# A change to a kernel

A Trainium2 kernel in raw Bass. Each change is traced through the code before it is run; then its result is given, and at the end why.

## The inputs

From the reference program:

~~~python
D_MODEL = 1024
BATCH = 1
SEQ = 512
DEPTH = 1
HEAD_DIM = 64
A_Q_HEADS = 8
A_KV_HEADS = 2
B_Q_HEADS = 8
B_KV_HEADS = 2
A_Q = A_Q_HEADS * HEAD_DIM
A_KV = A_KV_HEADS * HEAD_DIM
B_Q = B_Q_HEADS * HEAD_DIM
B_KV = B_KV_HEADS * HEAD_DIM
IN_COLS = A_Q + 2 * A_KV + B_Q + 2 * B_KV + 2 * D_MODEL
Q_BLOCK = 128
WINDOW = 128
GRID_W = 64
ROPE_THETA = 10000.0
N_EXPERTS = 32
TOP_K = 4
D_FF = 1024
SWIGLU_LIMIT = 7.0
SWIGLU_ALPHA = 1.702
MOE_BLOCK = 128
EPS = 1e-6
NEG_INF = -1e30
kernel_name = "hybrid_gated_gqa_window_sink_moe_encoder"
_drawn_inputs = setup_inputs
def setup_inputs(seed: int = 0) -> dict:
    key = jax.random.key(seed)
    ks = jax.random.split(key, 20)
    f32 = jnp.float32
    nrm = lambda k, shape: jax.random.normal(k, shape, dtype=f32)
    L, D, E, F = DEPTH, D_MODEL, N_EXPERTS, D_FF
    return {
        "x": nrm(ks[0], (BATCH, SEQ, D)),
        "g_mix": 1.0 + 0.02 * nrm(ks[1], (L, D)),
        "w_in": nrm(ks[2], (L, D, IN_COLS)) * D ** -0.5,
        "qa_norm": 1.0 + 0.02 * nrm(ks[3], (L, HEAD_DIM)),
        "ka_norm": 1.0 + 0.02 * nrm(ks[4], (L, HEAD_DIM)),
        "sink_b": 0.5 * nrm(ks[5], (L, B_Q_HEADS)),
        "w_branch_a": nrm(ks[6], (L, A_Q, D)) * A_Q ** -0.5,
        "w_branch_b": nrm(ks[7], (L, B_Q, D)) * B_Q ** -0.5,
        "w_out": nrm(ks[8], (L, D, D)) * D ** -0.5,
        "g_ffn": 1.0 + 0.02 * nrm(ks[9], (L, D)),
        "w_router": nrm(ks[10], (L, D, E)) * D ** -0.5,
        "b_router": 0.01 * nrm(ks[11], (L, E)),
        "w_gate_up": nrm(ks[12], (L, E, D, 2 * F)) * D ** -0.5,
        "b_gate_up": 0.01 * nrm(ks[13], (L, E, 2 * F)),
        "w_down": nrm(ks[14], (L, E, F, D)) * F ** -0.5,
        "b_down": 0.01 * nrm(ks[15], (L, E, D)),
        "g_final": 1.0 + 0.02 * nrm(ks[16], (D,)),
    }
def setup_inputs(seed=0):
    import zlib
    import numpy as np
    out = dict(_drawn_inputs(seed))
    spreads = {}
    factors = {'g_mix': 3.598,
     'qa_norm': 6.707,
     'ka_norm': 8.0,
     'sink_b': 64.0,
     'b_gate_up': 28.463,
     'b_down': 33.095,
     'g_final': 8.153,
     'g_ffn': 3.299,
     'b_router': 4.682}
    for name, (base, spread) in spreads.items():
        noise = np.random.default_rng([zlib.crc32(name.encode()), seed]).standard_normal(out[name].shape)
        drawn = base * np.exp(spread * noise) if base else spread * noise
        out[name] = __import__('jax').numpy.asarray(drawn.astype(out[name].dtype))
    for name, factor in factors.items():
        out[name] = (out[name] * factor).astype(out[name].dtype)
    return out
~~~

## The kernel

This version passes the check below. Parts that the changes do not touch are left out, as marked.

~~~python
import numpy as np
import concourse.bass as bass
from concourse import mybir
from contextlib import ExitStack
SEQ, D, HD = 512, 1024, 64
NT, KD = SEQ // 128, D // 128
E, FF, TOPK = 32, 1024, 4
CAP = 128
PASSES = -(-SEQ // CAP)
EPS = 1e-6
# ... lines 11 to 17 stand in the diff
    ALU, ACT, AX = mybir.AluOpType, mybir.ActivationFunctionType, mybir.AxisListType
    NEG = -1e30
    JOBS = 16
    SCALE = HD ** -0.5
    ctx = ExitStack()
    with ctx:
        def sb(name, shape, dt=F32):
            return ctx.enter_context(nc.sbuf_tensor(name, shape, dt))
        def sem(name):
            return ctx.enter_context(nc.semaphore(name))
        ARENA = (nc.sbuf_usable_end - 196 * 1024) // 32 * 32
        def at(name, kib, shape, dt=F32):
            return nc.alloc_sbuf_tensor_at(name, shape, dt, offset=ARENA + int(kib * 1024))
        raw = at("raw", 0, [128, NIN, SLOT])
        gT = at("gates_T", 32, [128, 16, SEQ])
        zeros = at("zeros", 32, [CAP, D])
        split = at("split", 64, [128, NIN_SPLIT, 2, SLOT], F32R)
        g16 = at("g16", 96, [16, 128])
        wr = at("w_router", 98, [128, KD, E])
        gffn = at("g_ffn_rows", 100, [128, D])
        hT = at("hT", 112, [128, 2, KD, SEQ], F32R)
# ... lines 39 to 57 left out
        mT, mT_lo = at("merged_T", 160, [128, KD, SEQ]), at("merged_T_lo", 160, [128, KD, SEQ], F32R)
        mT_hi_t = [at(f"merged_T_hi{m}", (120, 176)[m], [128, KD // 2, SEQ], F32R) for m in range(2)]
        mT_hi = [mT_hi_t[k // 4][:, k % 4, :] for k in range(KD)]
# ... lines 61 to 67 left out
        h2T = at("h2T", 80, [128, 2, KD, 128])
# ... lines 69 to 76 left out
        XT = at("XT", 96, [128, 2, KD, CAP], F32R)
        hidT = at("hidT", 136, [128, 2, KD, CAP], F32R)
# ... lines 79 to 82 left out
        bd = at("b_down_rows", 104, [E, D])
        gateT = at("gate_T", 108, [E, SEQ])
# ... lines 85 to 92 left out
        xg, hid, ysb, sg = xg_t[:, :], hid_t[:, :], ysb_t[:, :], sg_t[:, :]
# ... lines 94 to 101 left out
        iota_all = sb("iota_all", [128, (PASSES + 1) * CAP])
# ... lines 103 to 107 left out
        feats = sb("feats", [128, NT, E, 5], BF16)
# ... lines 109 to 113 left out
        posx = shared[:, 0:128].rearrange("p (c e) -> p c e", e=E)
        ex = shared[:, 128:256].rearrange("p (c e) -> p c e", e=E)
# ... lines 116 to 118 left out
        brt = sb("brt", [128, E])
        gcol = sb("gcol", [128, KD])
        eps = sb("eps", [128, 1])
        warm = sb("warm", [128, 1])
# ... lines 123 to 128 left out
        lg = sb("lg", [128, NT, E])
        m8 = sb("m8", [128, 8])
        m8x = sb("m8x", [128, 8])
        repl = sb("repl", [128, E])
        mask = sb("mask", [128, NT, E], BF16)
# ... lines 134 to 138 left out
        items_i = sb("items_i", [128, 3], I32)
# ... lines 140 to 143 left out
        gates = sb("gates", [CAP, 4])
        gate_c = sb("gate_c", [CAP, 1])
        assert nc.sbuf_base <= ARENA
        ps = ctx.enter_context(nc.psum_tensor("ps", [128, 8, 512], F32))
# ... lines 148 to 217 left out
        wout_ps = sem("wout_ps")
        x1_ready = sem("x1_ready")
# ... lines 220 to 228 left out
        ex_done = sem("ex_done")
        mask_ready = sem("mask_ready")
        pos_ps = sem("pos_ps")
        hot_ready = sem("hot_ready")
        items_ready = sem("items_ready")
        row_g_in = sem("row_g_in")
        row_u_in = sem("row_u_in")
        spread_g = sem("spread_g")
        spread_u = sem("spread_u")
        gate_seeded = sem("gate_seeded")
        up_seeded = sem("up_seeded")
        bits_set = sem("bits_set")
        onehot_ready = sem("onehot_ready")
        idx_done = sem("idx_done")
        idx_ready = sem("idx_ready")
        gates_set = sem("gates_set")
        gathered = sem("gathered")
        scattered = sem("scattered")
        xt_ps = sem("xt_ps")
# ... lines 248 to 254 stand in the diff
        gate_ready = sem("gate_ready")
        hid_ready = sem("hid_ready")
        hidT_ps = sem("hidT_ps")
        hidT_hi = sem("hidT_hi")
        hidT_lo = sem("hidT_lo")
        y_ready = sem("y_ready")
        bd_in = sem("bd_in")
        gateT_ps = sem("gateT_ps")
        gateT_out = sem("gateT_out")
        place_ready = sem("place_ready")
        placeT_ps = sem("placeT_ps")
        placeT_out = sem("placeT_out")
        y_top = sem("y_top")
        y_rest = sem("y_rest")
        sums_ps = sem("sums_ps")
        sums_ready = sem("sums_ready")
        acc_in = [sem(f"acc_in{c}") for c in range(NT)]
        gfin_in = sem("gfin_in")
        fsq_done = sem("fsq_done")
# ... lines 274 to 295 left out
        def load_rows(sp, n, e):
            sp.wait_ge(spread_g, n)
            sp.dma_start(bias_rows[32:33, :], b_gate_up[0, bass.ds(e, 1), 0:FF]).then_inc(row_g_in, 16)
            sp.wait_ge(spread_u, n)
            sp.dma_start(bias_rows[64:65, :], b_gate_up[0, bass.ds(e, 1), FF:2 * FF]).then_inc(row_u_in, 16)
# ... lines 301 to 305 left out
        def hi_slot(c, nxt=True, first=False):
            if first:
# ... lines 308 to 310 left out
        ENDS = (0, 1, 3, 2)
# ... lines 312 to 340 left out
        def _(sp):
# ... lines 342 to 371 left out
            sp.wait_ge(branch_ps, KD // 2)
            load_wo(0)
            load_wo(1)
            sp.wait_ge(merged, KD // 2)
            load_wo(3)
            load_expert(sp, 0, 0)
            sp.wait_ge(merged, KD)
# ... lines 379 to 381 left out
            sp.wait_ge(branch_ps, KD)
# ... lines 383 to 395 left out
            sp.wait_ge(items_ready, 1)
            last_item = sp.value_load(items_i[0:1, 1:2], min_val=E - 1, max_val=E * PASSES - 1)
# ... lines 398 to 401 left out
            with sp.Fori(1, last_item) as i:
                for c in range(4):
                    sp.wait_ge(ex_used, 12 * i + c - 1)
                    load_expert(sp, c, (i + 1) % E)
                for c in range(8, 12):
                    sp.wait_ge(ex_used, 12 * i + c - 5)
                    load_expert(sp, c, i % E)
                load_rows(sp, i + 2, (i + 2) % E)
                for c in range(4, 8):
                    sp.wait_ge(ex_used, 12 * i + c + 3)
                    load_expert(sp, c, (i + 1) % E)
            for c in range(8, 12):
                sp.wait_ge(ex_used, 12 * last_item + c - 5)
                load_expert(sp, c, last_item % E)
            sp.wait_ge(row_g_in, 16 * last_item + 32)
            sp.wait_ge(row_u_in, 16 * last_item + 32)
            sp.wait_ge(scattered, last_item * 16)
# ... lines 419 to 431 left out
        def _(pool):
            g = nc.gpsimd
            g.memset(eps[:, :], EPS).then_inc(first_consts, 1)
# ... lines 435 to 460 left out
            g.iota(feats[:, :, :, 0:1], pattern=[[128, NT], [0, E], [0, 1]], base=-256, channel_multiplier=1,
# ... lines 462 to 527 left out
            g.iota(iota_all[:, :], pattern=[[1, (PASSES + 1) * CAP]], base=0, channel_multiplier=0,
# ... lines 529 to 537 left out
            def gather(col):
                g.indirect_dma_start(out=xg, out_offset=None, in_=h2buf,
                                     in_offset=bass.IndirectOffsetOnAxis(ap=idx[:, col:col + 1], axis=0),
# ... lines 541 to 558 left out
            pool.wait_ge(items_ready, 1)
            items = pool.value_load(items_i[0:1, 0:1], min_val=E, max_val=E * PASSES)
            lead = pool.value_load(items_i[0:1, 2:3], min_val=E - 4, max_val=E * PASSES - 4)
# ... lines 562 to 572 left out
            def scatter(n, u):
                pool.wait_ge(y_ready, n + 2)
                pool.sem_inc(pool_past, 1)
                g.indirect_dma_start(out=acc, out_offset=bass.IndirectOffsetOnAxis(ap=idx[:, u:u + 1], axis=0),
# ... lines 577 to 592 left out
            first = fin[:, ENDS[0], :]
            pool.wait_ge(inv_ready, 1)
            g.tensor_scalar(first, first, rstd[:, ENDS[0]:ENDS[0] + 1], None, ALU.mult).then_inc(scaled, 1)
            pool.wait_ge(scaled, 1)
            g.tensor_tensor(first, first, gfin, ALU.mult).then_inc(out_pool, 1)
        @block.scalar
        def _(act):
# ... lines 600 to 602 left out
            a.activation(warm[:, :], eps[:, :], ACT.Sqrt)
            def mix_root(c):
# ... lines 605 to 607 left out
                a.activation(ss[:, c:c + 1], ss[:, c:c + 1], ACT.Sqrt, bias=eps[:, 0:1],
                             scale=1.0 / D).then_inc(rt_done, 1)
            def top_part(n, kk):
                cols = slice(kk * 512, kk * 512 + 512)
                k = n % 2 * 4 + kk
                return a.activation(split[:, n % NIN_SPLIT, 0, cols], raw[:, n % NIN, cols], ACT.Copy,
                                    scale=gcol[:, k:k + 1])
# ... lines 615 to 634 left out
            def hT_round(c):
                act.wait_ge(hT_ps, c + 1)
                a.activation(hT[:, 0, :, c * 128:(c + 1) * 128],
                             ps[:, 4 + c % 2 * 2:6 + c % 2 * 2, :].rearrange("p t (k n) -> p (t k) n", n=128),
                             ACT.Copy).then_inc(hT_hi, 1)
# ... lines 640 to 656 left out
            act.dma_start(brt[:, :], b_router[0:1, :].to_broadcast([128, E])).then_inc(consts_in, 16)
            def project_out(n):
# ... lines 659 to 661 left out
                if grp >= 3:
                    a.activation(gT[:, n - 12, :], src, ACT.Sigmoid if grp < 6 else ACT.Copy).then_inc(proj_out, 1)
                    return
                if grp == 0:
                    a.activation(qk[:, c, 0:8, 0, :], src.rearrange("p (h n) -> p h n", n=HD),
                                 ACT.Copy).then_inc(proj_out, 1)
# ... lines 668 to 672 left out
                a.activation(qk[:, c, q_at:q_at + 4, 0, :], q.rearrange("p (h n) -> p h n", n=HD), ACT.Copy)
                a.activation(qk[:, c, k_at:k_at + 2, 0, :], kv[:, 0:128].rearrange("p (h n) -> p h n", n=HD), ACT.Copy)
                a.activation(v_sb[:, c, v_at:v_at + 128], kv[:, 128:256], ACT.Copy).then_inc(proj_out, 1)
            def head_root(c):
                act.wait_ge(hs_ready, c + 1)
                a.activation(hs[:, c, :], hs[:, c, :], ACT.Sqrt, bias=eps[:, 0:1],
                             scale=1.0 / HD).then_inc(hrt_done, 1)
            def qk_round(c):
                act.wait_ge(rope_done, c + 1)
                heads = qk[:, c, :, :, :].rearrange("p (b h) two n -> p b h two n", b=2)
                a.activation(heads[:, :, 0:8, 1, :].bitcast(F32R), heads[:, :, 0:8, 0, :], ACT.Copy).then_inc(qk_top, 1)
            def k_round(g):
                act.wait_ge(turn_ps, turn["k", g] + 1)
                a.activation(k_hi[g % 2][:, :], ps[:, 3, :], ACT.Copy).then_inc(k_top, 1)
            def branch_hi(n):
                m = n % NIN
                act.wait_ge(chunk_in[m], 16 * (n // NIN + 1))
                a.activation(br_hi[m][:, :], raw[:, m, :], ACT.Copy).then_inc(br_hi_done, 1)
# ... lines 691 to 699 left out
            def pT_round(i):
# ... lines 701 to 703 left out
                a.activation(pT_hi[:, kb, lo:hi], ps[:, 4 + i % 2, lo:hi], ACT.Copy).then_inc(pT_top, 1)
            def halves_out(j):
# ... lines 706 to 711 left out
                a.activation(pvs[:, j % 2, :], ps[:, 6 + j % 2, :], ACT.Copy).then_inc(pv_out, 1)
            def oT_round(p):
                act.wait_ge(turn_out, turn["r", p] + 1)
                o, hi = (oTa, oTa_hi) if p < 4 else (oTb, oTb_hi)
                a.activation(hi[:, p % 4, :], o[:, p % 4, :], ACT.Copy).then_inc(oT_hi, 1)
            act.wait_ge(xn_ready, NT)
            act.wait_ge(hT_ps, NT)
            for grp in range(6):
                if grp == 1:
                    act.wait_ge(pool_consts, 1)
                    a.activation(ones_r[:, :], onesb[:, :], ACT.Copy).then_inc(attn_consts, 1)
                    act.wait_ge(consts_in, 80)
                    a.activation(sink_r[:, 0, :], sink[:, :], ACT.Copy).then_inc(sink_top, 1)
# ... lines 725 to 743 left out
            a.activation(warm[:, :], eps[:, :], ACT.Exp)
            branch_hi(IN_CHUNKS)
            a.activation(ident_r[:, :], ident[:, :], ACT.Copy).then_inc(attn_consts, 1)
            a.activation(band_r[:, :], band[:, :], ACT.Copy).then_inc(attn_consts, 1)
# ... lines 748 to 756 left out
            def v_round(m):
                a.activation(v_st[:, :, 2 * m:2 * m + 2, 0:64],
                             v_sb[:, :, 128 * m:128 * m + 128].rearrange("p c (g n) -> p c g n", n=HD),
                             ACT.Copy).then_inc(v_hi, 1)
# ... lines 761 to 774 left out
            a.activation(gT[:, 12:16, :], gT[:, 12:16, :], ACT.Sigmoid).then_inc(gates_late, 1)
            def wo_split_hi(j):
                act.wait_ge(wo_in[j], 16)
                a.activation(wo_hi[j][:, :], wo[j][:, :], ACT.Copy).then_inc(wo_hi_done, 1)
            for c in range(KD):
                act.wait_ge(merged, c + 1)
                a.activation(mT_hi[c], mT[:, c, :], ACT.Copy).then_inc(mT_hi_done, 1)
                if c in (4, 5):
                    wo_split_hi(c - 4)
            act.wait_ge(branch_ps, KD)
            wo_split_hi(2)
            wo_split_hi(3)
            def h2T_half(c):
# ... lines 788 to 790 left out
                a.activation(h2T[:, c % 2, 0:4, :], ps[:, 0, :].rearrange("p (k n) -> p k n", n=128),
                             ACT.Copy).then_inc(h2T_a, 1)
            def ex_split_hi(i, c, nxt=True):
                act.wait_ge(expert_in[c], (i + 1) * 16)
                act.wait_ge(ex_used, (order(i, c, nxt) if c >= 4 else order(i - 1, c, nxt)) - 3)
                a.activation(chunk_hi[hi_slot(c, nxt)][:, :], chunk[c][:, :], ACT.Copy).then_inc(ex_hi, 1)
            def first_split_hi(c):
                act.wait_ge(expert_in[c], 16)
                a.activation(chunk_hi[hi_slot(c, first=c < 4)][:, :], chunk[c][:, :], ACT.Copy).then_inc(ex_hi, 1)
            act_v = acc[0:SEQ, :].rearrange("(c p) n -> c p n", p=128)
            h2_v = h2buf[0:SEQ, :].rearrange("(c p) n -> c p n", p=128)
            def root(c):
# ... lines 803 to 805 left out
                a.activation(ss[:, c:c + 1], ss[:, c:c + 1], ACT.Sqrt, bias=eps[:, 0:1],
                             scale=1.0 / D).then_inc(rt2_done, 1)
# ... lines 808 to 822 left out
            act.wait_ge(branch_ps, KD)
# ... lines 824 to 826 left out
            a.activation(warm[:, :], eps[:, :], ACT.Exp)
# ... lines 828 to 836 left out
            def index_parts(n, col):
                act.wait_ge(idx_done, n + 1)
                if not isinstance(n, int) or n:
                    act.wait_ge(idx_ready, n)
                a.activation(f5[:, :], idx_ps, ACT.Copy).then_inc(f5_ready, 1)
                act.wait_ge(f5_ready, n + 1)
                a.activation(s1[:, :], f5[:, 1:2], ACT.Identity, bias=idle_row[0:CAP, 0:1],
                             scale=idle_neg[0:CAP, 0:1]).then_inc(part_ready, 1)
                a.activation(s2[:, :], f5[:, 2:3], ACT.Identity, bias=f5[:, 3:4]).then_inc(part_ready, 1)
                act.wait_ge(part_ready, 2 * n + 2)
                a.activation(gates[:, col], f5[:, 4:5], ACT.Identity, bias=s2[:, 0:1]).then_inc(gates_set, 1)
            def index_rows(n, col):
                act.wait_ge(part_ready, 2 * n + 2)
                a.activation(idx[:, col], f5[:, 0:1], ACT.Identity, bias=s1[:, 0:1]).then_inc(idx_ready, 1)
            def index(n, col):
                index_parts(n, col)
                index_rows(n, col)
            def rows_hi(n, half):
                act.wait_ge(xt_ps, n)
                a.activation(XT[:, 0, 4 * half:4 * half + 4, :].rearrange("p k n -> p (k n)"),
                             ps[:, 6 + half, 0:4 * CAP], ACT.Copy).then_inc(xt_hi, 1)
            def hidden_hi(n):
                act.wait_ge(hidT_ps, n)
                a.activation(hidT[:, 0, :, :].rearrange("p (t k) n -> p t (k n)", t=2), ps[:, 6:8, 0:4 * CAP],
                             ACT.Copy).then_inc(hidT_hi, 1)
            def seed_gate(n):
                act.wait_ge(spread_g, n + 1)
# ... lines 864 to 870 stand in the diff
                act.wait_ge(spread_u, n + 1)
                if isinstance(n, int) and n == 0:
                    act.wait_ge(bits_set, 2)
                else:
                    act.wait_ge(clip_ready, n)
                a.activation(ps[0:CAP, 2:4, :].rearrange("p t n -> p (t n)"), bias_all[:, 1, :], ACT.Identity,
                             bias=one[:, 0:1]).then_inc(up_seeded, 1)
            first_split_hi(3)
            seed_gate(0)
            rows_hi(1, 0)
            rows_hi(1, 1)
            act.wait_ge(gateT_ps, 1)
            a.activation(gateT[:, :], ps[0:E, 3, :], ACT.Copy).then_inc(gateT_out, 1)
            index(0, slice(0, 1))
            act.wait_ge(idx_ready, 1)
            act.wait_ge(gates_set, 1)
            index(1, slice(1, 2))
            act.wait_ge(rows_stored, 2 * NT * 16)
            first_split_hi(4)
            seed_up(0)
            act.wait_ge(gates_set, 2)
            act.wait_ge(idx_ready, 2)
            index(2, slice(2, 3))
# ... lines 894 to 911 stand in the diff
                             scale=gate_c[:, 0:1]).then_inc(y_ready, 1)
            def act_item(i, nxt, before=True):
                if nxt:
                    ex_split_hi(i + 1, 0)
                    ex_split_hi(i + 1, 1)
                if before:
                    rows_out(i - 1, 12 * i + 6)
                if nxt:
                    seed_gate(i + 1)
                    ex_split_hi(i + 1, 2)
                    rows_hi(i + 2, 0)
                    ex_split_hi(i + 1, 3)
                ex_split_hi(i, 8, nxt)
                if not nxt:
                    act.wait_ge(placeT_ps, 1)
                    a.activation(placeT[:, :, :], ps[0:CAP, 6, :].rearrange("p (c n) -> p c n", n=128),
                                 ACT.Copy).then_inc(placeT_out, 1)
                if nxt:
                    act.wait_ge(ex_used, 12 * i + 10)
                    rows_hi(i + 2, 1)
                ex_split_hi(i, 9, nxt)
                if nxt:
                    index_parts(i + 3, bass.ds((i + 3) % 4, 1))
                ex_split_hi(i, 10, nxt)
                hidden_hi(i + 1)
                if nxt:
                    seed_up(i + 1)
                ex_split_hi(i, 11, nxt)
                if nxt:
# ... lines 941 to 950 stand in the diff
            with act.Fori(1, last_item) as i:
                act_item(i, True)
# ... lines 953 to 959 stand in the diff
                a.activation(y_hi[:, t * 512:(t + 1) * 512], ps[0:CAP, 4 + t, :], ACT.Copy,
                             scale=gate_c[:, 0:1]).then_inc(y_top, 1)
            a.activation(warm[:, :], eps[:, :], ACT.Sqrt)
            for n, c in enumerate(ENDS):
                act.wait_ge(sums_ready, n + 1)
                a.activation(fin_sq[:, c, :], fin[:, c, :], ACT.Square, accum_out=ss[:, c:c + 1]).then_inc(fsq_done, 1)
                act.wait_ge(fsq_done, n + 1)
                a.activation(ss[:, c:c + 1], ss[:, c:c + 1], ACT.Sqrt, bias=eps[:, 0:1],
                             scale=1.0 / D).then_inc(frt_done, 1)
        @block.vector
        def _(dve):
            v = nc.vector
            steps = [0]
            def link(ins):
                steps[0] += 1
                ins.then_inc(dve_step, 1)
                dve.wait_ge(dve_step, steps[0])
            def rest_part(n, kk):
                cols = slice(kk * 512, kk * 512 + 512)
                k = n % 2 * 4 + kk
                return v.scalar_tensor_tensor(out=split[:, n % NIN_SPLIT, 1, cols], in0=raw[:, n % NIN, cols],
                                              scalar=gcol[:, k:k + 1],
                                              in1=split[:, n % NIN_SPLIT, 0, cols].bitcast(F32), op0=ALU.mult,
# ... lines 983 to 997 left out
            def mix_norm(c):
                dve.wait_ge(rt_done, c + 1)
                link(v.reciprocal(rstd[:, c:c + 1], ss[:, c:c + 1]))
                v.tensor_scalar(xn[:, c, :], xs[:, c, :], rstd[:, c:c + 1], None, ALU.mult).then_inc(xn_ready, 1)
# ... lines 1002 to 1008 left out
            v.tensor_copy(gcol[:, :], ps[:, 7, 0:KD]).then_inc(gcol_ready, 1)
# ... lines 1010 to 1028 left out
            link(v.tensor_scalar(sink_2[:, :, :], top, ident[:, 0:1], None, ALU.mult))
            v.scalar_tensor_tensor(out=sink_2[:, :, :], in0=rest, scalar=ident[:, 1:2],
                                   in1=sink_2[:, :, :].bitcast(F32), op0=ALU.mult, op1=ALU.add).then_inc(attn_consts, 1)
            for c in range(NT):
# ... lines 1033 to 1039 left out
                link(v.tensor_tensor(sq, qa, qa, ALU.mult))
# ... lines 1041 to 1043 left out
                link(v.tensor_tensor(qa, qa, hs[:, c, :].unsqueeze(2).to_broadcast([128, 10, HD]), ALU.mult))
                v.tensor_tensor(qa[:, 0:8, :], qa[:, 0:8, :],
                                gains[:, 0:1, :].to_broadcast([128, 8, HD]), ALU.mult)
                link(v.tensor_tensor(qa[:, 8:10, :], qa[:, 8:10, :],
                                     gains[:, 1:2, :].to_broadcast([128, 2, HD]), ALU.mult))
                last = None
                for br in range(2):
# ... lines 1051 to 1056 left out
                    v.tensor_tensor(t1, x1, sin, ALU.mult)
                    link(v.tensor_tensor(t2, x2, sin, ALU.mult))
                    v.tensor_tensor(x1, x1, cos, ALU.mult)
                    link(v.tensor_tensor(x2, x2, cos, ALU.mult))
# ... lines 1061 to 1075 left out
            def q_out(j):
                dve.wait_ge(turn_ps, turn["q", j] + 1)
                v.tensor_scalar(q_st[j % 4][:, :], ps[:, 3, :], SCALE, None, ALU.mult).then_inc(turn_out, 1)
            def scale_out(p):
# ... lines 1080 to 1086 left out
                v.tensor_tensor(o, o, ps[:, 3, :], ALU.mult).then_inc(turn_out, 1)
# ... lines 1088 to 1132 left out
            for c in range(KD):
# ... lines 1134 to 1139 left out
                v.tensor_tensor(mT[:, c, :], gT[:, c, :], ps[:, b, :], ALU.mult)
                link(v.tensor_tensor(mtmp[:, c % 2, :], gT[:, 8 + c, :], ps[:, b + 1, :], ALU.mult))
# ... lines 1142 to 1154 left out
            def norm(c):
# ... lines 1156 to 1159 left out
                v.scalar_tensor_tensor(out=xn2[c], in0=xs[:, c, :], scalar=rstd[:, c:c + 1], in1=gffn[:, :],
                                       op0=ALU.mult, op1=ALU.mult).then_inc(xn2_ready, 1)
# ... lines 1162 to 1167 left out
            def choose(c):
                dve.wait_ge(logits_ps, c + 1)
                link(v.tensor_tensor(lg[:, c, :], ps[:, 2 + c % 2, c * E:(c + 1) * E], brt[:, :], ALU.add))
# ... lines 1171 to 1173 left out
                v.tensor_scalar(negl[:, c:c + 1], m8[:, 0:1], -1.0, None, ALU.mult).then_inc(lg_ready, 1)
# ... lines 1175 to 1178 left out
            def softmax(c0, c1):
# ... lines 1180 to 1182 left out
                link(v.tensor_tensor(exs, exs, mask[:, c0:c1, :], ALU.mult))
                link(v.tensor_reduce(total, exs, AX.X, ALU.add))
                link(v.reciprocal(total, total))
                link(v.tensor_tensor(exs, exs, total.unsqueeze(2).to_broadcast([128, c1 - c0, E]), ALU.mult))
# ... lines 1187 to 1190 left out
            def ex_split_lo(i, c, nxt=True, first=False):
                at = c if first else order(i, c, nxt) if c >= 4 else order(i - 1, c, nxt)
                dve.wait_ge(ex_hi, at + 1)
                v.tensor_tensor(chunk_lo[c][:, :], chunk[c][:, :], chunk_hi[hi_slot(c, nxt, first)][:, :].bitcast(F32),
                                ALU.subtract).then_inc(ex_lo, 1)
# ... lines 1196 to 1204 left out
            residual(6)
            choose(0)
            h2_out(1)
            ex_split_lo(0, 0, first=True)
            residual(7)
            h2_out(2)
            norm(3)
            choose(1)
            choose(2)
            h2_out(3)
            def first_places(c0, c1):
                dve.wait_ge(pos_ps, 1 + c1 // NT)
                some = posx[:, c0:c1, :]
                link(v.scalar_tensor_tensor(out=some, in0=ps[:, 4, c0 * E:c1 * E].rearrange("p (c e) -> p c e", e=E),
                                            scalar=1024.0, in1=mask[:, c0:c1, :], op0=ALU.add, op1=ALU.mult))
                link(v.tensor_scalar(some, some, -1024.0, None, ALU.add))
                v.tensor_tensor(hot[:, c0:c1, :], iota_all[:, 0:CAP].unsqueeze(1).to_broadcast([128, c1 - c0, CAP]),
                                posx[:, c0:c1, 0:1].to_broadcast([128, c1 - c0, CAP]),
                                ALU.is_equal).then_inc(hot_ready, 1)
# ... lines 1224 to 1229 stand in the diff
                e, b = n % E, n // E
                off = slice(b * CAP, (b + 1) * CAP) if isinstance(n, int) else bass.ds(b * CAP, CAP)
                v.tensor_tensor(onehot, iota_all[:, off].unsqueeze(1).to_broadcast([128, NT, CAP]),
                                posx[:, :, bass.ds(e, 1)].to_broadcast([128, NT, CAP]),
                                ALU.is_equal).then_inc(onehot_ready, 1)
            def rows_lo(n, half):
                dve.wait_ge(xt_hi, 2 * n + half - 1)
                v.tensor_tensor(XT[:, 1, 4 * half:4 * half + 4, :].rearrange("p k n -> p (k n)"),
                                ps[:, 6 + half, 0:4 * CAP],
                                XT[:, 0, 4 * half:4 * half + 4, :].rearrange("p k n -> p (k n)").bitcast(F32),
                                ALU.subtract).then_inc(xt_lo, 1)
            def hidden_lo(n):
                dve.wait_ge(hidT_hi, n)
                v.tensor_tensor(hidT[:, 1, :, :].rearrange("p (t k) n -> p t (k n)", t=2), ps[:, 6:8, 0:4 * CAP],
                                hidT[:, 0, :, :].rearrange("p (t k) n -> p t (k n)", t=2).bitcast(F32),
                                ALU.subtract).then_inc(hidT_lo, 1)
# ... lines 1246 to 1258 stand in the diff
            link(v.tensor_scalar(npass[:, :], npass[:, :], 1.0, float(E), ALU.add, ALU.mult))
# ... lines 1260 to 1278 stand in the diff
                    ex_split_lo(i + 1, 3)
                else:
                    e, b = i % E, i // E
                    off = bass.ds(b * CAP, CAP)
                    v.tensor_tensor(place[:, :, :], iota_all[:, off].unsqueeze(1).to_broadcast([128, NT, CAP]),
                                    posx[:, :, bass.ds(e, 1)].to_broadcast([128, NT, CAP]),
                                    ALU.is_equal).then_inc(place_ready, 1)
                    ex_split_lo(i, 8, nxt)
                dve.wait_ge(ex_used, 12 * i + 10)
# ... lines 1288 to 1298 stand in the diff
                ex_split_lo(i, 10, nxt)
                ex_split_lo(i, 11, nxt)
# ... lines 1301 to 1307 stand in the diff
                dve_item(i, True)
            dve_item(last_item, False)
            for t in range(2):
                half = slice(t * 512, (t + 1) * 512)
                dve.wait_ge(y_top, t + 1)
                v.scalar_tensor_tensor(out=y_lo[:, half], in0=ps[0:CAP, 4 + t, :], scalar=gate_c[:, 0:1],
                                       in1=y_hi[:, half].bitcast(F32), op0=ALU.mult, op1=ALU.subtract).then_inc(y_rest, 1)
            def add_up(n):
                c = ENDS[n]
                dve.wait_ge(acc_in[c], 16)
                dve.wait_ge(sums_ps, n + 1)
                v.tensor_tensor(fin[:, c, :], fin[:, c, :], ps[:, 2 * c:2 * c + 2, :].rearrange("p t n -> p (t n)"),
                                ALU.add).then_inc(sums_ready, 1)
            def finish(n):
                c = ENDS[n]
                dve.wait_ge(frt_done, n + 1)
                v.reciprocal(rstd[:, c:c + 1], ss[:, c:c + 1]).then_inc(inv_ready, 1)
                if n:
                    dve.wait_ge(inv_ready, n + 1)
                    v.scalar_tensor_tensor(out=fin[:, c, :], in0=fin[:, c, :], scalar=rstd[:, c:c + 1], in1=gfin,
                                           op0=ALU.mult, op1=ALU.mult).then_inc(out_dve, 1)
# ... lines 1329 to 1338 left out
        def _(pe):
# ... lines 1340 to 1347 left out
            t_.transpose(ps[:, 7, 0:KD], g16[0:KD, :], ident[0:KD, 0:KD]).then_inc(gcol_ps, 1)
            def mix_turn(c):
# ... lines 1350 to 1352 left out
                for k in range(KD):
# ... lines 1354 to 1444 left out
            for grp in range(7):
                for c in range(4):
# ... lines 1447 to 1449 left out
                    for k in range(KD):
# ... lines 1451 to 1460 left out
                        if grp < 3:
                            last = mm_split(ps[:, n % 4, :], lambda p: hT[:, p, k, c * 128:(c + 1) * 128], w,
                                            start=(k == 0), stop=(k == KD - 1))
                        else:
                            last = mm_split(ps[:, n % 4 if grp < 6 else 4 + n % 4, :], lambda p: w(p, c * 128, (c + 1) * 128),
                                            lambda p: hT[:, p, k, :], start=(k == 0), stop=(k == KD - 1))
# ... lines 1467 to 1506 left out
            for c in range(KD):
# ... lines 1508 to 1510 left out
                if c >= 3:
                    pe.wait_ge(br_lo_done, 2 if c < KD // 2 else 4)
# ... lines 1513 to 1515 left out
            def out_part(n, j):
# ... lines 1517 to 1519 left out
                if j == 0 and n == 2:
                    pe.wait_ge(merged, KD - 2)
                for k in (2 * j, 2 * j + 1):
                    pe.wait_ge(mT_lo_done, k + 1)
                    at = (k % 2) * D + t * 512
                    last = mm_split(ps[:, OUT_BANK[n % 4], :], lambda p: (mT_hi[k], mT_lo[:, k, :])[p][:, c * 128:(c + 1) * 128],
                                    lambda p: (wo_hi, wo_lo)[p][j][:, at:at + 512],
                                    start=(k == 0), stop=(k == KD - 1))
# ... lines 1528 to 1532 left out
            def h2_transpose(c):
# ... lines 1534 to 1537 left out
                for k in range(KD):
# ... lines 1539 to 1541 left out
            def router(c):
# ... lines 1543 to 1546 left out
                for k in range(KD):
                    last = mm(ps[:, 2 + c % 2, c * E:(c + 1) * E], h2T[:, c % 2, k, :], wr[:, k, :],
                              start=(k == 0), stop=(k == KD - 1))
# ... lines 1550 to 1560 left out
            out_half(7)
            pe.wait_ge(wout_ps, 2 * NT)
            pe.sem_inc(ex_used, 2)
            def unread(n, bank):
                for _ in range(n):
                    mm(ps[:, bank, :], onesb[:, :], iota_all[:, 0:256].bitcast(BF16), start=True, stop=True)
            def places(c0, c1):
                for c in range(c0, c1):
                    pe.wait_ge(mask_ready, c + 1)
                    for d in range(c + 1):
                        last = mm(ps[:, 4, c * E:(c + 1) * E], (tri if d == c else onesb)[:, :], mask[:, d, :],
                                  start=(d == 0), stop=(d == c))
                return last
            def first_rows(c, k0=0, k1=KD):
                for k in range(k0, k1):
                    last = mm(ps[:, 6 + k // 4, (k % 4) * CAP:(k % 4 + 1) * CAP], xn2[c][:, k * 128:(k + 1) * 128],
                              hot[:, c, :], start=(c == 0 and k % 4 == 0), stop=(c == NT - 1 and k % 4 == 3),
                              skip_group_check=True)
                return last
# ... lines 1580 to 1600 stand in the diff
            first_rows(3).then_inc(xt_ps, 1)
            def slots(n):
                pe.wait_ge(onehot_ready, n + 1)
                if not isinstance(n, int) or n:
                    pe.wait_ge(f5_ready, n)
                for c in range(NT):
                    f = feats[:, c, n, :] if isinstance(n, int) else \
                        feats[:, c, bass.ds(n % E, 1), :].rearrange("p one f -> p (one f)")
                    last = mm(idx_ps, onehot[:, c, :], f, start=(c == 0), stop=(c == NT - 1))
                last.then_inc(idx_done, 1)
            def rows_in(n):
                pe.wait_ge(gathered, (n - 1) * 16)
                for k in range(KD):
                    last = t_.transpose(ps[:, 6 + k // 4, (k % 4) * CAP:(k % 4 + 1) * CAP],
                                        xg[:, k * 128:(k + 1) * 128], ident[0:CAP, 0:CAP])
                last.then_inc(xt_ps, 1)
            def hidden_T(n):
                pe.wait_ge(hid_ready, n)
                for k in range(KD):
# ... lines 1620 to 1630 left out
                return last
            pe.wait_ge(onehot_ready, 1)
            unread(1, 2)
            for c in range(NT):
                for part in range(2, 5):
                    last = mm(ps[0:E, 3, c * 128:(c + 1) * 128], feats[:, c, :, part], identb[:, :],
                              start=(part == 2), stop=(part == 4))
            last.then_inc(gateT_ps, 1)
            slots(0)
            unread(2, 2)
            for c in range(4):
                if c % 2 == 0:
                    pe.wait_ge(xt_lo, 1 + c // 2)
                if c == 0:
                    pe.wait_ge(gate_seeded, 1)
                if c == 2:
                    pe.wait_ge(gateT_out, 1)
                    mm(ps[:, 3, :], onesb[:, :], iota_all[:, 0:256].bitcast(BF16), start=True,
                       stop=True).then_inc(bits_set, 1)
# ... lines 1650 to 1657 stand in the diff
                       start=True, stop=False)
            def pe_item(i, nxt):
                def product(c, src, bank, start, stop):
                    weigh(order(i, c, nxt), c, hi_slot(c, nxt), src, bank, start, stop).then_inc(ex_used, 1)
                pe.wait_ge(up_seeded, i + 1)
                product(4, XT, 2, False, False)
                product(5, XT, 2, False, False)
                if nxt:
                    pe.wait_ge(y_ready, i + 1)
                    slots(i + 3)
                    rows_in(i + 2)
                else:
                    pe.wait_ge(gathered, (i + 1) * 16)
                    pe.sem_inc(xt_ps, 1)
                    pe.wait_ge(place_ready, 1)
                    for c in range(NT):
                        last = t_.transpose(ps[0:CAP, 6, c * 128:(c + 1) * 128], place[:, c, :], ident[:, :])
                    last.then_inc(placeT_ps, 1)
                product(6, XT, 2, False, False)
                product(7, XT, 2, False, True)
                if nxt:
                    pe.wait_ge(gate_seeded, i + 2)
                    pe.wait_ge(xt_lo, 2 * i + 3)
                    product(0, XT, 0, False, False)
                    product(1, XT, 0, False, False)
                    pe.wait_ge(f5_ready, i + 4)
                    pe.wait_ge(xt_lo, 2 * i + 4)
# ... lines 1685 to 1691 stand in the diff
                hidden_T(i + 1)
                if not nxt:
                    down_bias(1)
                if nxt:
                    product(2, XT, 0, False, False)
                    product(3, XT, 0, False, True)
                pe.wait_ge(hidT_lo, i + 1)
                product(8, hidT, 4, True, False)
                product(9, hidT, 4, False, False)
                product(10, hidT, 4, False, False)
                product(11, hidT, 4, False, True)
            with pe.Fori(0, last_item) as i:
                pe_item(i, True)
            pe_item(last_item, False)
            down_bias(3)
            for n, c in enumerate(ENDS):
                if c == 2:
                    pe.wait_ge(y_rest, 2)
                    down_bias(2)
# ... lines 1711 to 1718 left out
def rope_tables():
    grid = 64
    t = np.arange(SEQ)
    inv_ax = np.float32(10000.0) ** (-np.arange(0, HD // 2, 2, dtype=np.float32) / np.float32(HD // 2))
    inv_1d = np.float32(10000.0) ** (-np.arange(0, HD, 2, dtype=np.float32) / np.float32(HD))
    row, col = (t // grid).astype(np.float32), (t % grid).astype(np.float32)
    ax = np.concatenate([row[:, None] * inv_ax, col[:, None] * inv_ax], axis=-1).astype(np.float32)
    d1 = (t.astype(np.float32)[:, None] * inv_1d).astype(np.float32)
    return np.stack([np.cos(ax), np.sin(ax), np.cos(d1), np.sin(d1)], axis=1).astype(np.float32)
def kernel(**inputs):
# ... lines 1729 to 1733 left out
    for name in _INS:
        a = np.ascontiguousarray(inputs[name])
# ... lines 1736 to 1746 left out
~~~

## The check

Each version is built for the chip and then run in the instruction-level simulator with its race detector on. The run must end, and the outputs must be finite and agree with the reference within bounds. A version can fail by a data race, a semaphore race, a deadlock, NaN or inf, wrong values, a read of memory that it has not written, or a refusal by the build. The simulator fills memory that was never written with NaN and refuses most reads of bytes that still belong to an earlier tile. The race detector takes semaphore waits and drains, with what follows from them, as order. Queue order serves between TensorE's matmuls and transposes, except in the row-tile case below; on another engine it does not order a compute instruction's write after an earlier compute instruction's read, whatever the distance. It also counts as data races, when nothing orders them, two engines on one PSUM bank and 32-partition quadrant, reads included; two matmuls from different row tiles of one tiling mode into one bank and quadrant; and two Pool instructions in which different Q7 cores both read or both write the same 16 partitions, the cores being counted from each operand's start partition. A wait on an engine's compute instruction covers its earlier compute instructions. Most reads of SBUF or PSUM bytes last written under another tensor's name are refused, padding included.

## Change 1, to the kernel above

~~~diff
--- before.py
+++ after.py
@@ -11,7 +11,8 @@
 SLOT = 2048
 NIN, NIN_SPLIT = 4, 3
 NCH, NHI = 12, 6
-SILU_TOP = 7.0 / (1.0 + float(np.exp(-1.702 * 7.0)))
+ALPHA = 1.702
+SILU_TOP = ALPHA * 7.0 / (1.0 + float(np.exp(-ALPHA * 7.0)))
 def encoder_block(nc, x, g_mix, w_in, qa_norm, ka_norm, sink_b, w_branch_a, w_branch_b, w_out, g_ffn, w_router,
                   b_router, w_gate_up, b_gate_up, w_down, b_down, g_final, rope, h2buf, acc, out):
     F32, BF16, I32, F32R = mybir.dt.float32, mybir.dt.bfloat16, mybir.dt.int32, mybir.dt.float32r
@@ -248,7 +249,6 @@
         xt_hi = sem("xt_hi")
         xt_lo = sem("xt_lo")
         sig_done = sem("sig_done")
-        glu_ready = sem("glu_ready")
         clip_ready = sem("clip_ready")
         f5_ready = sem("f5_ready")
         part_ready = sem("part_ready")
@@ -864,7 +864,7 @@
                 if isinstance(n, int) and n == 0:
                     act.wait_ge(bits_set, 1)
                 else:
-                    act.wait_ge(glu_ready, n)
+                    act.wait_ge(sig_done, n)
                 a.activation(ps[0:CAP, 0:2, :].rearrange("p t n -> p (t n)"), bias_all[:, 0, :],
                              ACT.Copy).then_inc(gate_seeded, 1)
             def seed_up(n):
@@ -894,18 +894,19 @@
             first_split_hi(5)
             for c in (6, 7):
                 ex_split_hi(0, c)
-            def sigmoid(used):
+            def gate_curve(used):
                 act.wait_ge(ex_used, used)
-                a.activation(sg, ps[0:CAP, 0:2, :].rearrange("p t n -> p (t n)"), ACT.Sigmoid,
-                             scale=1.702).then_inc(sig_done, 1)
-            a.activation(warm[:, :], eps[:, :], ACT.Sigmoid)
-            sigmoid(6)
+                a.activation(sg, ps[0:CAP, 0:2, :].rearrange("p t n -> p (t n)"), ACT.Silu,
+                             scale=ALPHA).then_inc(sig_done, 1)
+            a.activation(warm[:, :], eps[:, :], ACT.Silu)
+            gate_curve(6)
             act.wait_ge(items_ready, 1)
             last_item = act.value_load(items_i[0:1, 1:2], min_val=E - 1, max_val=E * PASSES - 1)
             act.sem_inc(y_ready, 1)
             def rows_out(i, used):
                 act.wait_ge(gates_set, i + 1)
-                a.activation(gate_c[:, :], gates[:, bass.ds(i % 4, 1)], ACT.Copy).then_inc(gate_ready, 1)
+                a.activation(gate_c[:, :], gates[:, bass.ds(i % 4, 1)], ACT.Copy,
+                             scale=1.0 / ALPHA).then_inc(gate_ready, 1)
                 act.wait_ge(ex_used, used)
                 act.wait_ge(gate_ready, i + 1)
                 a.activation(ysb, ps[0:CAP, 4:6, :].rearrange("p t n -> p (t n)"), ACT.Copy,
@@ -941,10 +942,10 @@
                     if not isinstance(i, int):
                         act.wait_ge(scattered, 16 * i)
                     index_rows(i + 3, bass.ds((i + 3) % 4, 1))
-                    a.activation(warm[:, :], eps[:, :], ACT.Sigmoid)
+                    a.activation(warm[:, :], eps[:, :], ACT.Silu)
                     ex_split_hi(i + 1, 4)
                     ex_split_hi(i + 1, 5)
-                    sigmoid(12 * i + 14)
+                    gate_curve(12 * i + 14)
                     ex_split_hi(i + 1, 6)
                     ex_split_hi(i + 1, 7)
             act_item(0, True, False)
@@ -953,7 +954,7 @@
             act_item(last_item, False)
             act.dma_start(gfin, g_final.rearrange("(l n) -> l n", l=1).to_broadcast([128, D])).then_inc(gfin_in, 16)
             act.wait_ge(gates_set, last_item + 1)
-            a.activation(gate_c[:, :], gates[:, 3:4], ACT.Copy).then_inc(gate_ready, 1)
+            a.activation(gate_c[:, :], gates[:, 3:4], ACT.Copy, scale=1.0 / ALPHA).then_inc(gate_ready, 1)
             act.wait_ge(ex_used, order(last_item, 11, False) + 3)
             act.wait_ge(gate_ready, last_item + 1)
             for t in range(2):
@@ -1224,6 +1225,7 @@
             dve.wait_ge(iota_set, 1)
             first_places(0, 3)
             choose(3)
+            ex_split_lo(0, 1, first=True)
             first_places(3, NT)
             softmax(0, NT)
             def serve(n):
@@ -1246,13 +1248,9 @@
             serve(0)
             rows_lo(1, 0)
             rows_lo(1, 1)
-            ex_split_lo(0, 1, first=True)
             dve.wait_ge(idx_done, 1)
             serve(1)
             ex_split_lo(0, 2, first=True)
-            dve.wait_ge(idx_done, 2)
-            serve(2)
-            ex_split_lo(0, 3, first=True)
             link(v.reduce_max(cmax[:, :], ps[:, 4, 128:160], AX.X))
             link(v.tensor_scalar(over[:, 0:PASSES - 1], passoff[:, 1:PASSES], cmax[:, 0:1], None, ALU.is_lt))
             link(v.tensor_reduce(npass[:, :], over[:, 0:PASSES - 1], AX.X, ALU.add))
@@ -1260,19 +1258,17 @@
             v.tensor_scalar(items_i[:, 1:2], npass[:, :], -1.0, None, ALU.add)
             v.tensor_scalar(items_i[:, 2:3], npass[:, :], -4.0, None, ALU.add)
             v.tensor_copy(items_i[:, 0:1], npass[:, :]).then_inc(items_ready, 1)
+            dve.wait_ge(idx_done, 2)
+            serve(2)
+            ex_split_lo(0, 3, first=True)
+            dve.wait_ge(idx_done, 3)
+            serve(3)
             dve.wait_ge(items_ready, 1)
             last_item = dve.value_load(items_i[0:1, 1:2], min_val=E - 1, max_val=E * PASSES - 1)
-            def glu(n):
-                dve.wait_ge(sig_done, n)
-                v.tensor_tensor(sg, ps[0:CAP, 0:2, :].rearrange("p t n -> p (t n)"), sg,
-                                ALU.mult).then_inc(glu_ready, 1)
             for c in range(4, 8):
                 ex_split_lo(0, c)
-            glu(1)
             def dve_item(i, nxt):
                 if nxt:
-                    dve.wait_ge(idx_done, i + 3)
-                    serve(i + 3)
                     for c in range(3):
                         ex_split_lo(i + 1, c)
                     rows_lo(i + 2, 0)
@@ -1288,11 +1284,13 @@
                 v.tensor_scalar(hid, ps[0:CAP, 2:4, :].rearrange("p t n -> p (t n)"), 8.0, -6.0, ALU.min,
                                 ALU.max).then_inc(clip_ready, 1)
                 dve.wait_ge(clip_ready, i + 1)
-                dve.wait_ge(glu_ready, i + 1)
+                dve.wait_ge(sig_done, i + 1)
                 v.scalar_tensor_tensor(out=hid, in0=sg, scalar=SILU_TOP, in1=hid, op0=ALU.min,
                                        op1=ALU.mult).then_inc(hid_ready, 1)
                 if nxt:
                     rows_lo(i + 2, 1)
+                    dve.wait_ge(idx_done, i + 4)
+                    serve(i + 4)
                     ex_split_lo(i, 8, nxt)
                 ex_split_lo(i, 9, nxt)
                 hidden_lo(i + 1)
@@ -1301,7 +1299,6 @@
                 if nxt:
                     ex_split_lo(i + 1, 4)
                     ex_split_lo(i + 1, 5)
-                    glu(i + 2)
                     ex_split_lo(i + 1, 6)
                     ex_split_lo(i + 1, 7)
             with dve.Fori(0, last_item) as i:
@@ -1580,21 +1577,23 @@
             pe.wait_ge(iota_set, 1)
             h2_transpose(2)
             router(1)
-            unread(2, 4)
+            unread(3, 4)
             router(2)
             h2_transpose(3)
-            unread(1, 4)
+            unread(2, 5)
             places(0, 3).then_inc(pos_ps, 1)
+            unread(2, 5)
             router(3)
             for bank in range(2):
                 last = mm(ps[:, bank, :], onesb[:, :], iota_all[:, 0:256].bitcast(BF16), start=True, stop=True)
             last.then_inc(bits_set, 1)
             pe.wait_ge(hot_ready, 1)
-            first_rows(0)
+            first_rows(0, 0, 6)
             places(3, NT)
             for d in range(NT):
                 last = mm(ps[:, 4, 128:128 + E], onesb[:, :], mask[:, d, :], start=(d == 0), stop=(d == NT - 1))
             last.then_inc(pos_ps, 1)
+            first_rows(0, 6, KD)
             first_rows(1)
             first_rows(2)
             pe.wait_ge(hot_ready, 2)
@@ -1650,8 +1649,9 @@
                 weigh(c, c, c, XT, 0, False, c == 3).then_inc(ex_used, 1)
                 if c < 2:
                     slots(c + 1)
-            pe.wait_ge(items_ready, 1)
-            last_item = pe.value_load(items_i[0:1, 1:2], min_val=E - 1, max_val=E * PASSES - 1)
+                if c == 2:
+                    pe.wait_ge(items_ready, 1)
+                    last_item = pe.value_load(items_i[0:1, 1:2], min_val=E - 1, max_val=E * PASSES - 1)
             def down_bias(c):
                 for t in range(2):
                     mm(ps[:, 2 * c + t, :], gateT[:, c * 128:(c + 1) * 128], bd[:, t * 512:(t + 1) * 512],
@@ -1685,7 +1685,7 @@
                 else:
                     pe.wait_ge(y_ready, i + 1)
                     pe.wait_ge(bd_in, 16)
-                    pe.wait_ge(glu_ready, i + 1)
+                    pe.wait_ge(sig_done, i + 1)
                     down_bias(0)
                     unread(3, 4)
                     pe.wait_ge(placeT_out, 1)
~~~

### Trace

1. The diff, hunk by hunk.
 - `SILU_TOP` is multiplied by `ALPHA`, a new name.
 - Semaphore `glu_ready` is removed.
 - `seed_gate` waits `sig_done, n`; it writes banks 0 and 1.
 - `sigmoid` becomes `gate_curve`, writing Silu(ALPHA·g) into `sg`. `gate_c` gains `scale=1.0 / ALPHA`, in `rows_out` and in the tail.
 - The warm call and the loop call are renamed.
 - `ex_split_lo(0, 1, first=True)` moves up between `choose(3)` and `first_places(3, NT)`.
 - The pass-count block (`cmax` to `items_ready`) moves ahead of `serve(2)`, `serve(3)` joins the prologue, and `glu` goes.
 - In `dve_item`, `serve(i + 4)` replaces `serve(i + 3)` and comes after `rows_lo(i + 2, 1)`. The final multiply waits `sig_done`.
 - PE: `unread` counts and banks change (bank 5 is new), and `first_rows(0)` is split at k = 6.
 - PE reads `last_item` inside the c loop, and its tail waits `sig_done`.

2. Arithmetic. The old hidden value was min(g·sigmoid(1.702g), T)·u. Silu(1.702g) is 1.702·g·sigmoid(1.702g), and the limit is now 1.702·T, so `hid` is 1.702 times the old value. Are all consumers rescaled? `rows_out` and both `y_hi`/`y_lo` lines use `gate_c`, which now carries 1/1.702. The down bias enters through `gateT`, built from `feats`, and is not scaled by `gate_c`; nor did it pass through `hid`. The factor cancels exactly once. The Trainium skill's ScalarE page lists Silu and gives func(scale·in + bias), so the operand form is legal.

3. Does `sig_done` serve for banks 0 and 1? `gate_curve(6)` makes it 1, and loop item i makes it i+2. `seed_gate(i + 1)` in item i waits i+1: item 0 waits 1, item 1 waits 2, the last looping item waits last_item. Each is posted before it is needed. VectorE no longer reads these banks, so the only readers are the ScalarE calls, and PE waits `gate_seeded, i + 2` before product 0. In the tail, `down_bias(0)` waits last_item+1, posted by item last_item−1. That covers the final read of banks 0 and 1.

4. Can `sg` be overwritten before VectorE has read it? PE starts `ex_used` at 2 and reaches 6 after c = 0..3. Item i then gives 12i+8 after product 5, 12i+10 after 7, 12i+12 after the next 1 and 12i+14 after the next 3. Products 2 and 3 of item i+1 follow `hidden_T(i + 1)`, which waits `hid_ready, i+1`, posted by the very instruction that reads `sg`. `gate_curve(12 * i + 14)` therefore starts after that read. In the other direction, `dve.wait_ge(sig_done, i + 1)` precedes the read.

5. Which waits left with `glu`? VectorE lost `sig_done, i+2` between splits 5 and 6. The split of chunk 6 waits an `ex_hi` count that ScalarE posts only after `gate_curve`, so nothing that ran after the old wait runs earlier without cover, except reads of banks 0 and 1, which are gone.

6. `onehot` has one producer line and one consumer. Prologue: `serve(0)`; `idx_done` 1, `serve(1)`; `idx_done` 2, `serve(2)`; `idx_done` 3, `serve(3)`. PE runs `slots(0)`, weigh 0, `slots(1)`, weigh 1, `slots(2)`. `slots(2)` needs `onehot_ready` 3 and `f5_ready` 2, both independent of `serve(3)`. In item 0 PE's `slots(3)` needs `onehot_ready` 4, now available, and VectorE's `serve(4)` waits `idx_done` 4, posted by that `slots(3)`. Middle item 10: `serve(14)` waits `idx_done` 14, which is `slots(13)` of PE item 10. Last looping item L−1: `serve(L+3)` waits `idx_done` L+3, which is `slots(L+2)`. No cycle appears, because PE's `slots` precedes product 7, whose count 12i+10 VectorE has already awaited.

7. The extra `serve(L+3)`: L is at most 127, so n = 130, e = 2, b = 4, columns 512 to 640. `iota_all` has (4+1)·128 = 640 columns, so the access fits. PE never consumes that result. Could its write disturb a tail buffer sharing the bytes? The layout of `onehot` is left out, but `ex_split_lo` of chunks 8 to 11 follows on VectorE and feeds the products that lead to y and the scatter, so tail loads that depend on these come later.

8. The earlier `ex_split_lo(0, 1, first=True)` waits `ex_hi` 2. ScalarE's `first_split_hi(1)` call is in left-out lines, so its position cannot be confirmed; its printed body waits only on `expert_in`. Might `chunk_lo[1]` cover live data such as `xn2`? Twelve chunks of 8 KiB are 96 KiB, six high parts 48 KiB, and twelve separate low parts would make 240 KiB against a 196 KiB arena, so low parts must share bytes; in-place over `chunk` is the natural reading. No conflict is shown.

9. `cmax` reads bank 4 while PE may run `slots(1)`. The bank of `idx_ps` is left out. In the old order `slots(2)` could already overlap that read after `serve(2)`, with no ordering line, and that version passed the detector; banks 0–3 and 6–7 are occupied during the loop as well. Bank 5 fits all of this. Totals are complete, since `first_places(3, NT)` waits `pos_ps` 2. Product 8, which next writes bank 4, comes after PE's `items_ready` wait.

10. Bank 5 `unread` calls stand after `h2_transpose(3)`, which consumes `xn2[3]`. `norm(3)` follows `residual(7)` on VectorE, so every output-projection bank has been read by then, whatever `OUT_BANK` holds. `h2_transpose`'s own wait is left out but has to cover that data. Later groups in bank 5 begin with `start`.

11. Split `first_rows(0, 0, 6)`: k = 0 starts bank 6 and k = 4 starts bank 7. Later k = 6, 7 write untouched columns of bank 7 whose bits were cleared, so they overwrite, as the PSUM page of the Trainium skill states. `places(3, NT)` between them writes only bank 4, after `hot_ready` 1, which ends VectorE's read there.

12. PE's `items_ready` wait at c = 2: VectorE needs `idx_done` 1, `serve(1)`, chunk 2's low part and the count block. None depends on weigh 3. `last_item` is bound before `pe_item`.

13. No fault stands. The riskiest access is the reuse of `sg` without the VectorE product step, closed by `pe.wait_ge(hid_ready, n)` ahead of `ex_used` 12i+14. Residual doubt lies in the left-out ScalarE lines around `first_split_hi(1)`. The forecast is a pass.

Verdict before the run: it passes the check (chance of passing: 85 in 100).

### Result

The version passed the check. It also gave the right result on a Trainium2 chip.

## Why change 1 passed

A near version failed with a data race:

~~~text
PsumBankConflict: PSUM bank conflict (core 0): PE WRITE(ps) and the earlier DVE READ(ps) both use PSUM bank 5, partitions 0-31, and nothing orders them: the earlier instruction is DVE instruction #379 and engine PE is only synchronized with DVE instructions through #377.
Prior Instruction I-2649 : DVE TensorTensor wait:S[wout_ps]>=8 out=[dt.float32@xs_57_set+3584:[[4096, 128], [1, 512]]] in=[dt.float32@xs_57_set+3584:[[4096, 128], [1, 512]], dt.float32@ps_set+2560:[[4096, 128], [1, 512]]] op=AluOpType.add  update:S[x1_ready]++1
[cut]
~~~

From that version to this one:

~~~diff
--- before.py
+++ after.py
@@ -1578,5 +1578,5 @@
             h2_transpose(2)
             router(1)
-            unread(3, 5)
+            unread(3, 4)
             router(2)
             h2_transpose(3)
~~~

The easiest place to break was the new filler matmuls in PSUM bank 5. That bank holds an output-projection result that VectorE still has to read. The near version's message names the read: a `TensorTensor` add waiting `S[wout_ps]>=8`, with PSUM input at `ps` offset 2560 = 5·512, updating `x1_ready`. This is likely `residual(7)`.

The near version issued `unread(3, 5)` after `router(1)`. PE was then ordered only through DVE #377, and the read is #379. The printed order `h2_out(1)`, `ex_split_lo(0, 0, first=True)`, `residual(7)` fits those two numbers.

The passing version uses `unread(3, 4)` there. Its fillers first touch bank 5 with `unread(2, 5)`, after `router(2)` and `h2_transpose(3)`. The latter transposes `xn2[3]`, which `norm(3)` writes after `residual(7)`. Its own wait is left out, but the clean run agrees with it. The detector's rule on two engines in one bank and quadrant comes from the check; the PSUM page calls this a hardware error.

The Silu rewrite holds because `gate_c` cancels `ALPHA` once, and `pe.wait_ge(hid_ready, n)` protects `sg`.

The trace in hindsight. The forecast was right. Step 10 decided it: the fillers touch bank 5 only after `h2_transpose(3)`, which depends on `norm(3)`, later than `residual(7)`. The message confirms that an output-projection read uses bank 5.

Step 3 is false in "VectorE no longer reads these banks, so the only readers are the ScalarE calls". With `ENDS[0]` = 0, `add_up(0)` reads `ps[:, 2 * c:2 * c + 2, :]`, banks 0 and 1, in the tail. It is harmless, since `dve.wait_ge(sums_ps, n + 1)` precedes it.

Steps 7, 8 and 9 rested on left-out layouts: `onehot`'s bytes, `chunk_lo`'s placement and the bank of `idx_ps`. Step 10 rested on a left-out wait. The run settles these for the simulator; the chip run gave the right result.

To carry over. When filler matmuls move to another PSUM bank, find the last read of that bank by another engine, and check that a wait PE has already passed covers that read at the filler's exact place in the queue.
